# A change to a kernel

A Trainium2 kernel in raw Bass for eight cores. Each change is traced through the code before it is run; then its result is given, and at the end why.

## The inputs

From the reference program:

~~~python
D_MODEL = 1024
BATCH = 4
SEQ = 8192
DEPTH = 1
D_MIX = D_MODEL
D_ATTN = D_MIX // 2
D_SGU = D_MIX - D_ATTN
ATTN_HEADS = 4
ATTN_HEAD_DIM = D_ATTN // (2 * ATTN_HEADS)
ATTN_V_DIM = 2 * ATTN_HEAD_DIM
SGU_GROUPS = 4
SGU_GROUP_DIM = D_SGU // SGU_GROUPS
CHUNK = 128
Q_BLOCK = 128
D_IN = 3 * D_ATTN + 2 * D_SGU
D_FF = -(-8 * D_MODEL // (3 * 256)) * 256
DEEPNORM_ALPHA = (2 * DEPTH) ** 0.25
DEEPNORM_BETA = (8 * DEPTH) ** -0.25
LN_EPS = 1e-5
RMS_EPS = 1e-5
kernel_name = "hymba_diffattn_sgu_deepnorm_adaln"
def setup_inputs(seed: int = 0) -> dict:
    key = jax.random.key(seed)
    ks = jax.random.split(key, 24)
    L, D = DEPTH, D_MODEL
    nrm = lambda k, shape, s: jax.random.normal(k, shape, jnp.float32) * s
    return {
        "x": nrm(ks[0], (BATCH, SEQ, D), 1.0),
        "c": nrm(ks[1], (BATCH, D), 1.0),
        "w_ada": nrm(ks[2], (L, D, 6 * D), 0.1 * D ** -0.5),
        "b_ada": nrm(ks[3], (L, 6 * D), 0.01),
        "w_in": nrm(ks[4], (L, D, D_IN), D ** -0.5),
        "lambda_q1": nrm(ks[5], (L, ATTN_HEAD_DIM), 0.1),
        "lambda_k1": nrm(ks[6], (L, ATTN_HEAD_DIM), 0.1),
        "lambda_q2": nrm(ks[7], (L, ATTN_HEAD_DIM), 0.1),
        "lambda_k2": nrm(ks[8], (L, ATTN_HEAD_DIM), 0.1),
        "subln_g": 1.0 + nrm(ks[9], (L, ATTN_V_DIM), 0.02),
        "sgu_ln_g": 1.0 + nrm(ks[10], (L, D_SGU), 0.02),
        "sgu_ln_b": nrm(ks[11], (L, D_SGU), 0.02),
        "w_spatial": nrm(ks[12], (L, SGU_GROUPS, CHUNK, CHUNK), 0.5 * CHUNK ** -0.5),
        "b_spatial": 1.0 + nrm(ks[13], (L, SGU_GROUPS, CHUNK), 0.1),
        "w_out": nrm(ks[14], (L, D_MIX, D), DEEPNORM_BETA * D_MIX ** -0.5),
        "ln1_g": 1.0 + nrm(ks[15], (L, D), 0.02),
        "ln1_b": nrm(ks[16], (L, D), 0.02),
        "w_gate": nrm(ks[17], (L, D, D_FF), D ** -0.5),
        "w_up": nrm(ks[18], (L, D, D_FF), D ** -0.5),
        "w_down": nrm(ks[19], (L, D_FF, D), DEEPNORM_BETA * D_FF ** -0.5),
        "ln2_g": 1.0 + nrm(ks[20], (L, D), 0.02),
        "ln2_b": nrm(ks[21], (L, D), 0.02),
    }
~~~

## The kernel

This version passes the check below. Parts that the changes do not touch are left out, as marked.

~~~python
import numpy as np
from contextlib import ExitStack
import concourse.bass as bass
import concourse.mybir as mybir
from concourse.bass_utils import run_bass_kernel_spmd
F32 = mybir.dt.float32
BF16 = mybir.dt.bfloat16
AF = mybir.ActivationFunctionType
ALU = mybir.AluOpType
AX = mybir.AxisListType
D = 1024
SEQ = 8192
NB = 4
DIN = 2560
DFF = 2816
NSLOT = 8
ALPHA = float(2.0 ** 0.25)
LAM_INIT = 0.2
LN_EPS = 1e-5
RMS_EPS = 1e-5
NEG = -30000.0
WI_ORDER = (1, 2, 0, 4, 3)
class Chain:
    def __init__(self, sem):
        self.sem = sem
        self.n = 0
    def link(self, instr):
        instr.then_inc(self.sem, 1)
        self.n += 1
        return self.n
    def settle(self, eng):
        if self.n > 0:
            eng.wait_ge(self.sem, self.n)
def after(eng, sem, count):
    if count > 0:
        eng.wait_ge(sem, count)
HALVES = ("k", "v", "q", "a", "g", "p")
EVAC_ACT = ("q", "zv", "zu")
COST = {"k": 4, "v": 4, "q": 4, "a": 4, "g": 4, "p": 4, "zv": 8, "zu": 8, "s": 1, "fin": 1, "t": 2, "mf": 4, "mt": 2, "pad": 8, "ws": 1,
        "d0": 8, "d1": 8, "d2": 6}
PARTS = (0, 1, 2, 5, 3, 4)
# ... lines 42 to 57 left out
BATCHES, ENTRIES = key_runs()
PAIR0 = [sum(b[4] for b in BATCHES[:n]) for n in range(len(BATCHES) + 1)]
FIRST = [min([n for n, b in enumerate(BATCHES) if b[0] == j], default=0) for j in range(NSLOT)]
ENTRY0 = [min(n for n, b in enumerate(BATCHES) if b[5] == en) for en in range(len(ENTRIES))]
ENTRY1 = [max(n for n, b in enumerate(BATCHES) if b[5] == en) for en in range(len(ENTRIES))]
def two(*step):
    return [step + (0,), step + (1,)]
def mod_steps(i):
    return ([("mc", i, kc) for kc in range(8)] + [("mb", i), ("mf", i, 0), ("mf", i, 1)]
            + ([("mt", i)] if PARTS[i] not in (2, 5) else []))
def z_tail(j):
    return ([("zn1", j, tb) for tb in range(4)], [("zn2", j, tb) for tb in range(4)],
            [("s", j, g) for g in range(4)] + [("gost", j)])
def x_steps(j, t, a, b):
    return [("x", j, t, kc) for kc in range(a, b)]
def kvz(j, tail):
    zn1, zn2, sg = tail
    out = x_steps(j, 1, 0, 8) + x_steps(j, 0, 0, 8) if j == 0 else []
    for h in range(4):
        out += two("k", j, 1, h) + (x_steps(j, 0, 2 * h, 2 * h + 2) if j > 0 else [])
    out += [("kst", j, 1)]
    for h in range(4):
        out += two("k", j, 0, h) + zn1[h:h + 1]
    out += [("kst", j, 0)] + ([("lam",), ("ws",), ("lam2",)] if j == 0 else [])
    for tb in range(4):
        out += two("v", j, 1, tb) + zn2[tb:tb + 1]
    out += [("vst", j, 1)]
    for tb in range(4):
        out += two("v", j, 0, tb) + sg[tb:tb + 1]
    out += sg[4:] + [("vst", j, 0)]
    for h in range(4):
        out += two("q", j, h) + (x_steps(j + 1, 1, 2 * h, 2 * h + 2) if j + 1 < NSLOT else [])
    out += [("qst", j)]
    return out + [("zv", j, tb) for tb in range(4)] + [("zu", j, g) for g in range(4)]
def stage_a(j):
    out = []
    for tb in range(4):
        out += two("a", j, tb, 0) + two("a", j, tb, 1) + [("ln1a", j, tb)]
    return out
def stage_t(j):
    return [("t", j, kc) for kc in range(8)]
def stage_gu(j):
    out = []
    for fc in range(22):
        out += two("g", j, fc) + two("p", j, fc)
        if j > 0 and fc < 4:
            out += [("ln2a", j - 1, fc)]
        if j > 0 and 8 <= fc < 12:
            out += [("ln2b", j - 1, fc - 8)]
        if 12 <= fc < 16:
            out += [("xp", j, fc - 12)]
        if j > 0 and 14 <= fc < 18:
            out += [("yst", j - 1, fc - 14)]
            if j + 1 < NSLOT:
                out += [("xl", j + 1, fc - 14)]
    return out
def down(j, g):
    return [("d%d" % part, j, g // 4, g % 4) for part in range(3)]
def stage_dt(j):
    out = []
    for g in range(6):
        out += down(j, g)
        if g == 1 and j + 2 < NSLOT - 1:
            out += [("ml", j + 2)]
        if 1 <= g < 5:
            out += [("ln1b", j + 1, g - 1)]
    return out + stage_t(j + 1) + down(j, 6) + down(j, 7)
def attention(n0, n1):
    out, ends = [], {}
    for n, (j, h, half, i, pairs, en, first, last) in enumerate(BATCHES):
        if last:
            short = j == 0
            for kind, at in (("epb", 1), ("epc", 1), ("epd", 1 if short else 2), ("ep2", 2 if short else 3)):
                ends.setdefault(n + at, []).append((kind, j, h, half))
            if half == 1:
                ends.setdefault(n + (3 if short else 5), []).extend([("fin", j, h), ("mst", j, h)])
    for n in range(n0, n1):
        j, h, half, i, pairs, en, first, last = BATCHES[n]
        out.append([("u", n)] + ends.get(n, []))
        if j + 1 < NSLOT and n == FIRST[j + 1] - 3:
            out[-1].append(("ql", j + 1))
        if last:
            out[-1].append(("ep1", j, h, half))
    return out
def weave(units, fill):
    cost = lambda f: 0 if f[0] in ("zv", "zu") else COST.get(f[0], 0)
    total = sum(cost(f) for f in fill)
    out, given, at = [], 0, 0
    for k, unit in enumerate(units):
        out += unit
        due = total * (k + 1) / len(units)
        if unit[-1][0] == "ep1":
            due += 8
        while at < len(fill) and (given + cost(fill[at]) <= due or cost(fill[at]) == 0 or k == len(units) - 1):
            given += cost(fill[at])
            out.append(fill[at])
            at += 1
    return out
def spread(steps, extra, every):
    out, n = [], 0
    extra = list(extra)
    for s in steps:
        out.append(s)
        if s[0] in HALVES and s[-1] == 1:
            n += 1
            if extra and n % every == 0:
                out.append(extra.pop(0))
    return out + extra
def work_order():
    order = []
    for i in (0, 1):
        order += mod_steps(i)
    none = ([], [], [])
    order += kvz(0, none)
    order += [("ql", 0)]
    first = kvz(1, z_tail(0))
    casts = [("cast", n) for n in range(20)]
    cut = first.index(("vst", 1, 1)) + 1
    order += first[:cut] + [("att",)]
    order += weave(attention(0, 6), spread(first[cut:], casts[:2], 4))
    rest = []
    for j in range(2, NSLOT):
        rest += kvz(j, z_tail(j - 1))
    mods = [s for i in range(2, 6) for s in mod_steps(i)]
    rest = spread(rest, casts[2:], 5)
    rest = spread(rest, mods, 3)
    order += weave(attention(6, 148), rest + [("tr1",)])
    zn1, zn2, sg = z_tail(NSLOT - 1)
    a0 = stage_a(0)
    fill = zn1 + [("pad",)] * 6 + zn2 + a0[:10] + sg[:2] + a0[10:] + sg[2:] + [("ml", 1)]
    fill += [("pad",), ("ln1b", 0, 0), ("ln1b", 0, 1), ("pad",), ("ln1b", 0, 2), ("ln1b", 0, 3), ("pad",)] + stage_t(0) + [("tr2",)]
    for j in range(NSLOT - 1):
        fill += stage_gu(j)
        if j + 1 < NSLOT - 1:
            fill += stage_a(j + 1) + stage_dt(j)
    order += weave(attention(148, len(BATCHES)), fill)
    last = NSLOT - 1
    d = [down(last - 1, g) for g in range(8)]
    order += [("tail",)] + d[0] + [("epb", last, 3, 1), ("epc", last, 3, 1), ("epd", last, 3, 1)] + d[1]
    order += [("ep2", last, 3, 1), ("fin", last, 3), ("mst", last, 3), ("ml", last)] + d[2] + d[3] + stage_a(last) + d[4]
    order += [("ln1b", last, 0), ("ln1b", last, 1)] + d[5] + [("ln1b", last, 2), ("ln1b", last, 3)] + stage_t(last)
    order += d[6] + d[7] + stage_gu(last)
    for g in range(8):
        order += down(last, g)
        if g >= 4:
            order += [("ln2a", last, g - 4)]
        if g >= 5:
            order += [("ln2b", last, g - 5), ("yst", last, g - 5)]
    return order + [("ln2b", last, 3), ("yst", last, 3)]
def group_key(step):
    kind = step[0]
    if kind in HALVES:
        return step[:-1], step[-1] == 0, step[-1] == 1
    if kind in ("d0", "d1", "d2"):
        return ("d",) + step[1:], kind == "d0", kind == "d2"
    if kind in COST and kind != "pad":
        return step, True, True
    return None, False, False
def group_tables(order):
    number, bank, evac, before = {}, {}, {}, {}
    count = {"a": 0, "d": 0}
    holder = {}
    few, many = [6, 7], [6, 7, 0, 1, 2, 3, 4, 5]
    rot, turn = many, 0
    for step in order:
        if step[0] == "att":
            rot, turn = few, 0
        if step[0] == "tail":
            rot, turn = many, 0
            for b in range(6):
                holder.pop(b, None)
        key, begins, ends = group_key(step)
        if key is None:
            continue
        if begins:
            bank[key] = rot[turn % len(rot)]
            turn += 1
            before[key] = holder.get(bank[key])
            holder[bank[key]] = key
        if ends:
            number[key] = len(number) + 1
            by = "a" if (key[0] in EVAC_ACT or (key[0] == "t" and key[2] % 2 == 1)) else "d"
            count[by] += 1
            evac[key] = (by, count[by])
    return number, bank, evac, before
def weight_tiles(order):
    tiles, last = [], {}
    for step in order:
        key, begins, ends = group_key(step)
        if key is None or key[0] not in ("a", "g", "p", "d"):
            continue
        if key[0] == "a":
            use = [("wo", key[1], key[3])]
        elif key[0] == "d":
            use = [("wd", key[1], key[2], int(step[0][1]))]
        else:
            use = [("wg" if key[0] == "g" else "wu", key[1], key[2] // 4)]
        for t in use:
            if t not in last:
                tiles.append(t)
            last[t] = key
    return tiles, last
def build_nc():
    nc = bass.Bass("TRN2", target_bir_lowering=False)
    din = lambda name, shape: nc.dram_tensor(name, shape, F32, kind="ExternalInput").ap()
# ... lines 263 to 285 left out
    y = nc.dram_tensor("y", [NSLOT * 512, D], F32, kind="ExternalOutput").ap()
    scr = lambda name, shape: nc.dram_tensor(name, shape, BF16, kind="Internal").ap()
# ... lines 288 to 295 left out
    bcast = lambda src: src.rearrange("a b -> (a b)").partition_broadcast(128)
    ORDER = work_order()
    NUM, BANK, EVAC, BEFORE = group_tables(ORDER)
    TILES, TILE_END = weight_tiles(ORDER)
    TPOS = {t: i for i, t in enumerate(TILES)}
    NW = 6
    NR = 3
    NB_ = len(BATCHES)
    with ExitStack() as st:
        T = lambda name, shape, dt: st.enter_context(nc.sbuf_tensor(name, shape, dt))
        sem = lambda name: st.enter_context(nc.semaphore(name))
        ident = T("ident", [128, 128], F32)
        identb = T("identb", [128, 128], BF16)
        triB = T("triB", [128, 128], BF16)
        ones_t = T("ones_t", [128, 128], F32)
# ... lines 311 to 315 left out
        cols = T("cols", [128, 6, 8], F32)
# ... lines 317 to 324 left out
        Grow = [T("Grow%d" % i, [128, D], F32) for i in range(2)]
        PT = [T("PT%d" % i, [128, 2, 2, 2, 256], BF16) for i in range(2)]
        QT = [T("QT%d" % i, [128, 4, 512], BF16) for i in range(2)]
# ... lines 328 to 334 left out
        R = T("R", [128, 149504 // 4], F32)
        f32 = lambda at, n: R[:, at // 4:at // 4 + n]
        b16 = lambda at, n: R[:, at // 4:at // 4 + n // 2].bitcast(BF16)
        W = [b16(8192 * i, 4096).rearrange("p (k n) -> p k n", k=8) for i in range(NW)]
        xst = [f32(40960 + 2048 * k, 512) for k in range(8)]
        hT = [b16(57344 + 8192 * t, 4096).rearrange("p (k n) -> p k n", k=8) for t in range(2)]
        Kst = [b16(73728 + 4096 * t, 2048).rearrange("p (h n) -> p h n", h=4) for t in range(2)]
# ... lines 342 to 344 left out
        wch = [f32(98432 + 4096 * i, 1024) for i in range(4)]
        gv = [f32(114816 + 2048 * t, 512) for t in range(4)]
        vn = b16(123008, 2048).rearrange("p (t n) -> p t n", t=4)
        uT = f32(127104, 2048).rearrange("p (g n) -> p g n", g=4)
        goT = b16(135296, 2048).rearrange("p (g n) -> p g n", g=4)
        acc = f32(139392, 1024)
        modrow = f32(143488, 1024)
        wst = [f32(114816 + 8192 * i, 2048) for i in range(2)]
        lamt = f32(131200, 256)
        wspt = f32(132224, 512).rearrange("p (g s) -> p g s", g=4)
        x1 = [[f32(49152 + 16384 * s + 4096 * tb, 1024) for tb in range(4)] for s in range(2)]
        L1G, L1B, L2G, L2B = [f32(81920 + 4096 * i, 1024) for i in range(4)]
        mixT = b16(98304, 4096).rearrange("p (c n) -> p c n", c=8)
        hT2 = b16(106496, 4096).rearrange("p (k n) -> p k n", k=8)
        actT = b16(114688, 22 * 512).rearrange("p (f n) -> p f n", f=22)
        th = [f32(137216 + 2048 * i, 512) for i in range(2)]
        gs = [f32(141312 + 2048 * i, 512) for i in range(2)]
        rt = [f32(145408 + 2048 * i, 512) for i in range(2)]
        pst = st.enter_context(nc.psum_tensor("pst", [128, 8 * 512], F32))
        ps = [pst[:, i * 512:(i + 1) * 512] for i in range(8)]
# ... lines 365 to 380 left out
        lam_sum, lam_exp, lam_rdy, silu_c = sem("lam_sum"), sem("lam_exp"), sem("lam_rdy"), sem("silu_c")
        wch_ld = [sem("wch_ld%d" % b) for b in range(4)]
        brow_ld, mod_used, mod_acc, fold_rdy = sem("brow_ld"), sem("mod_used"), sem("mod_acc"), sem("fold_rdy")
        f_mm, fev_a, fev_d = sem("f_mm"), sem("fev_a"), sem("fev_d")
        x_ld = [sem("x_ld%d" % k) for k in range(8)]
        x_mod = sem("x_mod")
        kst_d, vst_d = [sem("kst_d%d" % t) for t in range(2)], [sem("vst_d%d" % t) for t in range(2)]
# ... lines 388 to 402 left out
        dve_seq, pool_seq = sem("dve_seq"), sem("pool_seq")
        def group_done(e, key):
            e.wait_ge(f_mm, NUM[key])
        def evacuated(e, key):
            by, n = EVAC[key]
            e.wait_ge(fev_a if by == "a" else fev_d, n)
        def bank_free(e, key):
            if BEFORE[key] is not None:
                evacuated(e, BEFORE[key])
        def tile_of(*t):
            return W[TPOS[t] % NW]
        def tile_loaded(e, *t):
            e.wait_ge(w_ld[TPOS[t] % NW], 16 * (TPOS[t] // NW + 1))
        def Oacc(m, tb):
            return ps[4 + m][:, tb * 129:tb * 129 + 129]
        def seen(n, tile):
            j, h, half, i = BATCHES[n][:4]
            d = i + tile - 8 * j
            if d < 0 or d > 3 or d < 2 * half:
                return 0, False
            return d - 2 * half, True
        def sp_program(e):
            e.wait_ge(pool_const, 1)
            e.dma_start(out=cact, in_=ccol).then_inc(ld_ccol, 16)
            def chunk_load(q):
                i, kc = q // 8, q % 8
                after(e, mod_used, q - 3)
                e.dma_start(out=wch[q % 4], in_=w_ada[kc * 128:(kc + 1) * 128, PARTS[i] * 1024:PARTS[i] * 1024 + 1024]).then_inc(wch_ld[q % 4], 16)
            def x_load(tau, kc):
                pos = tau + 1 if tau % 2 == 0 else tau - 1
                after(e, x_mod, 8 * (tau - 1) + kc + 1)
                e.dma_start(out=xst[kc], in_=xT[pos, :, kc * 512:(kc + 1) * 512]).then_inc(x_ld[kc], 16)
            def wi_load(s):
                at = WI_ORDER[s // 2] * 4096 + (s % 2) * 2048
                after(e, wi_rdy, s - 1)
                e.dma_start(out=wst[s % 2], in_=w_in[:, at:at + 2048]).then_inc(wst_ld[s % 2], 16)
            def xr_load(j, tb):
                r0 = j * 512 + tb * 128
                e.dma_start(out=x1[j % 2][tb], in_=xs[r0:r0 + 128, :]).then_inc(xr_ld[j % 2][tb], 16)
            def w_load(i):
# ... lines 443 to 455 left out
                e.dma_start(out=W[i % NW][:, 0:nk, 0:ncol], in_=src.rearrange("p (k n) -> p k n", k=nk)).then_inc(w_ld[i % NW], 16)
            def small_loads():
                e.dma_start(out=lamt, in_=bcast(lam4)).then_inc(ld_lam, 16)
                e.dma_start(out=wspt, in_=w_sp.rearrange("g t s -> t g s")).then_inc(ld_wsp, 16)
                e.dma_start(out=pbias[:, :], in_=pbias_d).then_inc(ld_pbias, 16)
                e.dma_start(out=subg[:, :], in_=bcast(subln_g)).then_inc(ld_subg, 16)
                e.dma_start(out=sgg[:, :], in_=bcast(sgu_g)).then_inc(ld_sg, 16)
                e.dma_start(out=sgb[:, :], in_=bcast(sgu_b)).then_inc(ld_sg, 16)
                e.dma_start(out=bsb[:, :, :].rearrange("p g t -> p (g t)"), in_=bcast(b_sp)).then_inc(ld_sg, 16)
                e.dma_start(out=l1c[:, 0, :], in_=ln1_gc).then_inc(ld_l1c, 16)
                e.dma_start(out=l1c[:, 1, :], in_=ln1_bc).then_inc(ld_l1c, 16)
# ... lines 467 to 473 left out
            for step in ORDER:
                kind = step[0]
                if kind == "mc":
                    q = 8 * step[1] + step[2]
                    if q < 12 or 16 <= q < 44:
                        chunk_load(q + 4)
                    if q in (6, 9):
                        wi_load((q - 6) // 3)
                    if q == 12:
                        for kc in range(8):
                            x_load(0, kc)
                        small_loads()
                        wi_load(2)
                        wi_load(3)
                    if step[2] == 0 and step[1] > 0:
                        e.wait_ge(mod_acc, step[1])
                        e.dma_start(out=brow[0:1, :], in_=b_ada[0:1, PARTS[step[1]] * 1024:PARTS[step[1]] * 1024 + 1024]).then_inc(brow_ld, 16)
                elif kind == "x":
                    j, t, kc = step[1:]
                    tau = 2 * j + 1 - t
                    if tau + 1 < 16:
                        x_load(tau + 1, kc)
                    if tau == 0 and kc == 7:
                        for s in range(4, 10):
                            wi_load(s)
                        for q in range(16, 20):
                            chunk_load(q)
                elif kind == "kst":
                    j, t = step[1], step[2]
                    evacuated(e, ("k", j, t, 3))
                    pos = 2 * j + t
                    e.dma_start(out=KTs[:, :, pos * 512:(pos + 1) * 512], in_=Kst[t][:, :, :]).then_inc(kst_d[t], 16)
                elif kind == "vst":
                    j, t = step[1], step[2]
# ... lines 508 to 515 left out
                elif kind == "ql":
                    j = step[1]
                    e.wait_ge(qst_d, 16 * (j + 1))
                    if j >= 2:
                        e.wait_ge(s_rdy, PAIR0[FIRST[j - 1]])
                    e.dma_start(out=QT[j % 2][:, :, :], in_=Qs[j]).then_inc(q_ld[j % 2], 16)
                elif kind == "gost":
# ... lines 523 to 529 left out
                elif kind == "tr1":
# ... lines 531 to 541 left out
                    for t in range(2):
                        e.wait_ge(kst_d[t], 16 * NSLOT)
                    for tb in range(4):
                        xr_load(0, tb)
# ... lines 546 to 549 left out
                    for t in range(2):
                        e.wait_ge(vst_d[t], 16 * NSLOT)
                    e.wait_ge(qst_d, 16 * NSLOT)
                    for tile_, src in ((L1G, ln1_g), (L1B, ln1_b), (L2G, ln2_g), (L2B, ln2_b)):
                        e.dma_start(out=tile_, in_=bcast(src)).then_inc(lnb_ld, 16)
# ... lines 555 to 577 left out
            for tb in range(4):
                e.wait_ge(y_st[tb], 16 * NSLOT)
        def pe_program(e):
            def scores(n):
                j, h, half, i, pairs, en, first, last = BATCHES[n]
                r = en % NR
                if n == ENTRY0[en]:
                    e.wait_ge(kr_ld[r], 16 * (en // NR + 1))
                if n == FIRST[j]:
                    e.wait_ge(q_ld[j % 2], 16 * (j // 2 + 1))
# ... lines 588 to 605 left out
            def values(n):
                j, h, half, i, pairs, en, first, last = BATCHES[n]
                r = en % NR
                if n == ENTRY0[en]:
                    e.wait_ge(vr_ld[r], 16 * (en // NR + 1))
                if first:
                    after(e, o_free, 8 * j + 2 * h + half)
# ... lines 613 to 624 left out
            for step in ORDER:
# ... lines 626 to 637 left out
                if kind == "att":
                    e.wait_ge(fev_d, n_d)
                    after(e, fev_a, n_a)
                    scores(0)
                    continue
                if kind == "tail":
                    e.wait_ge(p_rdy, PAIR0[NB_])
                    e.wait_ge(o_free, 8 * NSLOT)
                    continue
                if key is None:
                    continue
                if kind == "mf":
                    i, half = step[1], step[2]
                    e.wait_ge(mod_acc, i + 1)
                    ins = e.matmul(out=bk, lhsT=ones_t[:, :], rhs=acc[:, half * 512:(half + 1) * 512], start=True, stop=True)
                elif kind == "ws":
                    e.wait_ge(ws_masked, 1)
                    for g in range(4):
                        ins = e.transpose(out=bk[:, g * 128:(g + 1) * 128], in_=wspt[:, g, :], identity=ident[:, :])
                elif kind == "mt":
                    evacuated(e, ("mf", step[1], 1))
                    for kc in range(8):
                        ins = e.matmul(out=bk[:, kc:kc + 1], lhsT=modrow[0:1, kc * 128:(kc + 1) * 128], rhs=ones_t[0:1, 0:1],
                                       start=(kc == 0), stop=True, skip_group_check=True)
                elif kind == "k":
                    j, t, h, half = step[1:]
                    if (j, t, h, half) == (0, 1, 0, 0):
                        e.wait_ge(wi_rdy, 2)
                    for kc in range(4 * half, 4 * half + 4):
# ... lines 667 to 755 left out
        def act_program(e):
            e.wait_ge(ld_ccol, 16)
            e.activation(out=cact, in_=cact, func=AF.Silu).then_inc(silu_c, 1)
            for s in range(10):
                e.wait_ge(wst_ld[s % 2], 16 * (s // 2 + 1))
                e.activation(out=W[WI_ORDER[s // 2]][:, 4 * (s % 2):4 * (s % 2) + 4, :], in_=wst[s % 2].rearrange("p (k n) -> p k n", k=4),
                             func=AF.Identity).then_inc(wi_rdy, 1)
            stored = 0
            def ring_load(en):
                nonlocal stored
                j, h, c = ENTRIES[en]
                r = en % NR
                if en >= NR:
                    e.wait_ge(pv_done, ENTRY1[en - NR] + 1)
                if c + 1 > stored:
                    stored = c + 1
                    for t in range(2):
                        e.wait_ge(kst_d[t], 16 * stored)
                        e.wait_ge(vst_d[t], 16 * stored)
                e.dma_start(out=Kr[r][:, :], in_=KTs[:, h, c * 1024:(c + 1) * 1024]).then_inc(kr_ld[r], 16)
                e.dma_start(out=Vr[r][:, :, :], in_=Vs[:, h, 8 * c:8 * c + 8, :]).then_inc(vr_ld[r], 16)
            def weights(n):
                j, h, half, i, pairs, en, first, last = BATCHES[n]
                after(e, pv_done, n - 1)
                for pair in range(pairs):
                    g = PAIR0[n] + pair
                    e.wait_ge(s_rdy, g + 1)
                    src = pst[:, 1024 * (g % 2):1024 * (g % 2) + 1024]
                    dst = PT[n % 2][:, pair, :, :, :].rearrange("p m t n -> p (m t n)")
                    if i - 8 * j == 4:
                        e.activation(out=dst, in_=src, func=AF.Exp, bias=pbias[:, j:j + 1], scale=0.125).then_inc(p_rdy, 1)
                    else:
                        e.activation(out=dst, in_=src, func=AF.Exp, scale=0.125).then_inc(p_rdy, 1)
            for step in ORDER:
                kind = step[0]
                key, begins, ends = group_key(step)
                if kind == "lam":
                    e.wait_ge(lam_sum, 1)
                    e.activation(out=lsum[:, 2:4], in_=lsum[:, 0:2], func=AF.Exp).then_inc(lam_exp, 1)
                    e.wait_ge(ld_pbias, 16)
                elif kind == "att":
                    ring_load(0)
                    ring_load(1)
                    weights(0)
                elif kind == "u":
                    n = step[1]
                    if n + 1 < NB_:
                        weights(n + 1)
                    en = BATCHES[n][5]
                    if n == ENTRY0[en] and en + 2 < len(ENTRIES):
                        ring_load(en + 2)
                elif kind == "q" and ends:
                    j, h = step[1], step[2]
                    group_done(e, key)
                    if h == 0:
                        after(e, qst_d, 16 * j)
                    e.activation(out=Qst[:, h, :], in_=ps[BANK[key]], func=AF.Identity).then_inc(fev_a, 1)
                elif kind == "zv":
                    j, tb = step[1:]
                    group_done(e, key)
                    if tb == 0:
                        after(e, go_rdy, 4 * j)
                        if j == 0:
                            e.wait_ge(lam_rdy, 1)
                            e.wait_ge(wi_rdy, 10)
                    e.activation(out=gv[tb], in_=ps[BANK[key]], func=AF.Gelu_apprx_tanh).then_inc(fev_a, 1)
                elif kind == "zu":
                    j, g = step[1:]
                    group_done(e, key)
                    e.activation(out=uT[:, g, :], in_=ps[BANK[key]], func=AF.Gelu_apprx_tanh).then_inc(fev_a, 1)
                elif kind == "t" and step[2] % 2 == 1:
                    j, kc = step[1:]
# ... lines 828 to 830 left out
                    e.activation(out=hT2[:, kc, :], in_=ps[BANK[key]], func=AF.Identity, bias=fold[:, 1, kc:kc + 1],
                                 scale=fold[:, 0, kc:kc + 1]).then_inc(fev_a, 1)
                elif kind == "g" and ends:
                    j, fc = step[1], step[2]
                    group_done(e, key)
                    k = 22 * j + fc
                    if k == 0:
                        e.wait_ge(gost_d, 16 * NSLOT)
                    if k >= 2:
                        evacuated(e, ("g", (k - 2) // 22, (k - 2) % 22))
                    e.activation(out=th[fc % 2], in_=ps[BANK[key]], func=AF.Tanh, scale=0.5).then_inc(th_rdy, 1)
        def dve_program(e):
            seq = Chain(dve_seq)
# ... lines 844 to 848 left out
            for step in ORDER:
                kind = step[0]
                key, begins, ends = group_key(step)
                if kind == "mc":
                    i, kc = step[1:]
                    q = 8 * i + kc
                    e.wait_ge(wch_ld[q % 4], 16 * (q // 4 + 1))
                    if kc == 0:
                        if i > 0:
                            group_done(e, ("mf", i - 1, 1))
                        e.tensor_scalar(out=acc, in0=wch[q % 4], scalar1=cact[:, 0:1], scalar2=None, op0=ALU.mult).then_inc(mod_used, 1)
                    else:
                        e.wait_ge(mod_used, n_used)
                        e.scalar_tensor_tensor(out=acc, in0=wch[q % 4], scalar=cact[:, kc:kc + 1], in1=acc,
                                               op0=ALU.mult, op1=ALU.add).then_inc(mod_used, 1)
                    n_used += 1
                elif kind == "mb":
                    i = step[1]
                    e.wait_ge(brow_ld, 16 * (i + 1))
                    e.wait_ge(mod_used, n_used)
                    e.tensor_tensor(out=acc[0:1, :], in0=acc[0:1, :], in1=brow[0:1, :], op=ALU.add).then_inc(mod_acc, 1)
                elif kind == "mf":
                    i, half = step[1:]
                    part = PARTS[i]
                    group_done(e, key)
                    hs = slice(half * 512, half * 512 + 512)
                    if part in (2, 5):
                        e.tensor_scalar(out=Grow[part // 3][:, hs], in0=ps[BANK[key]], scalar1=1.0, scalar2=None,
                                        op0=ALU.add).then_inc(fev_d, 1)
                    else:
                        e.tensor_scalar(out=modrow[0:1, hs], in0=ps[BANK[key]][0:1, :], scalar1=0.0 if part in (0, 3) else 1.0,
                                        scalar2=None, op0=ALU.add).then_inc(fev_d, 1)
                elif kind == "mt":
                    i = step[1]
                    group_done(e, key)
                    e.tensor_copy(out=cols[:, PARTS[i], :], in_=ps[BANK[key]][:, 0:8]).then_inc(fev_d, 1)
                    if PARTS[i] == 4:
                        evacuated(e, key)
                        e.wait_ge(ld_l1c, 32)
                        seq.link(e.tensor_tensor(out=fold[:, 0, :], in0=cols[:, 4, :], in1=l1c[:, 0, :], op=ALU.mult))
                        seq.link(e.tensor_tensor(out=fold[:, 1, :], in0=cols[:, 4, :], in1=l1c[:, 1, :], op=ALU.mult))
                        seq.settle(e)
                        e.tensor_tensor(out=fold[:, 1, :], in0=fold[:, 1, :], in1=cols[:, 3, :], op=ALU.add).then_inc(fold_rdy, 1)
                elif kind == "lam":
                    e.wait_ge(ld_lam, 16)
# ... lines 894 to 902 left out
                elif kind == "ws":
                    group_done(e, key)
                    e.tensor_copy(out=wsT[:, :, :].rearrange("p g t -> p (g t)"), in_=ps[BANK[key]]).then_inc(fev_d, 1)
                elif kind == "lam2":
                    e.wait_ge(lam_exp, 1)
                    e.scalar_tensor_tensor(out=lamc, in0=lsum[:, 2:3], scalar=LAM_INIT, in1=lsum[:, 3:4],
                                           op0=ALU.add, op1=ALU.subtract).then_inc(lam_rdy, 1)
                elif kind == "x":
                    j, t, kc = step[1:]
# ... lines 912 to 916 left out
                            group_done(e, ("zu", j - 1, 3))
                        else:
                            group_done(e, ("v", j - 1, 1, 3))
                    e.wait_ge(x_ld[kc], 16 * (tau + 1))
                    e.tensor_scalar(out=hT[t][:, kc, :], in0=xst[kc], scalar1=cols[:, 1, kc:kc + 1], scalar2=cols[:, 0, kc:kc + 1],
                                    op0=ALU.mult, op1=ALU.add).then_inc(x_mod, 1)
                elif kind == "k" and ends:
                    j, t, h = step[1:4]
                    group_done(e, key)
                    if h == 0:
                        after(e, kst_d[t], 16 * j)
                    e.tensor_copy(out=Kst[t][:, h, :], in_=ps[BANK[key]]).then_inc(fev_d, 1)
                elif kind == "v" and ends:
                    j, t, tb = step[1:4]
                    group_done(e, key)
                    if tb == 0:
                        after(e, vst_d[t], 16 * j)
                        if j == 0:
                            e.wait_ge(pool_const, 1)
                    e.tensor_copy(out=Vst[t][:, :, tb, 0:128], in_=ps[BANK[key]].rearrange("p (h e) -> p h e", h=4)).then_inc(fev_d, 1)
                elif kind == "zn1":
                    j, tb = step[1:]
# ... lines 939 to 948 left out
                    seq.settle(e)
                    e.tensor_scalar(out=lnsm[:, tb, 0:4], in0=mv[:, :, 1], scalar1=LN_EPS, scalar2=None, op0=ALU.add).then_inc(z_var, 1)
                elif kind == "zn2":
                    j, tb = step[1:]
# ... lines 953 to 961 left out
                elif kind == "s":
                    j, g = step[1:]
                    group_done(e, key)
                    e.tensor_tensor(out=gv[g].rearrange("p (t n) -> p t n", t=4), in0=ps[BANK[key]].rearrange("p (t n) -> p t n", t=4),
                                    in1=bsb[:, g:g + 1, :].to_broadcast([128, 4, 128]), op=ALU.add).then_inc(fev_d, 1)
                    evacuated(e, key)
                    evacuated(e, ("zu", j, g))
# ... lines 969 to 971 left out
                elif kind == "ep1":
                    j, h, half = step[1:]
                    k = 8 * j + 2 * h + half + 1
                    seq.settle(e)
                    e.wait_ge(pv_done, max(n for n, b in enumerate(BATCHES) if b[:3] == (j, h, half)) + 1)
                    for m in range(2):
                        ins = e.tensor_copy(out=Ocp[:, 2 * m:2 * m + 2, :].rearrange("p a e -> p (a e)"), in_=ps[4 + m][:, 0:258])
# ... lines 979 to 993 left out
                elif kind == "epd":
                    seq.settle(e)
                    seq.link(e.reduce_sum(out=ss2, in_=t2b[:, :, :], axis=AX.X))
                    seq.settle(e)
                    e.tensor_scalar(out=rs2, in0=ss2, scalar1=float(128.0 * RMS_EPS), scalar2=None, op0=ALU.add).then_inc(rms_ss, 1)
                elif kind == "ep2":
                    j, h, half = step[1:]
# ... lines 1001 to 1005 left out
                elif kind == "fin":
# ... lines 1007 to 1009 left out
                    if k >= 2:
                        e.wait_ge(mst_d[h % 2], 16 * (k // 2))
                    e.tensor_copy(out=mst[h % 2][:, :], in_=psb[BANK[key]][:, 0:512]).then_inc(fev_d, 1)
                elif kind == "a" and ends:
                    j, tb, dh = step[1:4]
                    buf = x1[j % 2][tb][:, dh * 512:(dh + 1) * 512]
                    group_done(e, key)
                    e.tensor_tensor(out=rt[dh], in0=ps[BANK[key]], in1=Grow[0][:, dh * 512:(dh + 1) * 512], op=ALU.mult).then_inc(fev_d, 1)
                    evacuated(e, key)
                    if dh == 0:
                        e.wait_ge(xr_ld[j % 2][tb], 16 * (j // 2 + 1))
                    seq.link(e.scalar_tensor_tensor(out=buf, in0=buf, scalar=ALPHA, in1=rt[dh], op0=ALU.mult, op1=ALU.add))
                elif kind in ("ln1a", "ln2a"):
# ... lines 1023 to 1031 left out
                    e.tensor_scalar(out=sm[:, 14:15], in0=sm[:, 13:14], scalar1=LN_EPS, scalar2=None,
                                    op0=ALU.add).then_inc(ln2_var if which else ln1_var, 1)
                elif kind in ("ln1b", "ln2b"):
                    j, tb = step[1:]
# ... lines 1036 to 1041 left out
                    e.tensor_scalar(out=buf, in0=buf, scalar1=sm[:, 14:15], scalar2=sm[:, 15:16], op0=ALU.mult,
                                    op1=ALU.add).then_inc(yn_rdy if which else xn_rdy, 1)
                elif kind == "t" and step[2] % 2 == 0:
                    j, kc = step[1:]
# ... lines 1046 to 1048 left out
                    e.tensor_scalar(out=hT2[:, kc, :], in0=ps[BANK[key]], scalar1=fold[:, 0, kc:kc + 1], scalar2=fold[:, 1, kc:kc + 1],
                                    op0=ALU.mult, op1=ALU.add).then_inc(fev_d, 1)
                elif kind == "g" and ends:
                    j, fc = step[1:3]
# ... lines 1053 to 1153 left out
_NC_CACHE = {}
def _core_layout(c):
    b, p = c // 2, c % 2
    own, partner, vis = [], [], []
    for j in range(NSLOT):
        o = 2 * j + ((j & 1) ^ p)
        pr = 4 * j + 1 - o
        own.append(o)
        partner.append(pr)
        vis.append(pr < o)
    return b, own, partner, vis
def tiles_of(w, width):
    k = w.shape[0] // 128
    parts = [w[:, n:n + width].reshape(k, 128, -1).transpose(1, 0, 2).reshape(128, -1) for n in range(0, w.shape[1], width)]
    return np.ascontiguousarray(np.concatenate(parts, axis=1))
# ... lines 1169 to 1186 left out
        order = []
# ... lines 1188 to 1200 left out
def gather_out(results):
    out = np.zeros((NB, SEQ, D), np.float32)
    for core in range(8):
        b, own, partner, vis = _core_layout(core)
        yc = np.asarray(results[core]["y"]).reshape(NSLOT, 512, D)
        ob = out[b].reshape(16, 512, D)
        for j in range(NSLOT):
            ob[own[j]] = yc[j]
    return out
def kernel(**inputs):
    if "nc" not in _NC_CACHE:
        _NC_CACHE["nc"] = build_nc()
    nc = _NC_CACHE["nc"]
    maps = make_in_maps(inputs)
    res = run_bass_kernel_spmd(nc, maps, core_ids=list(range(8)))
    return gather_out(res.results)
~~~

## The check

Each version is built for the chip and then run in the instruction-level simulator with its race detector on. The run must end, and the outputs must be finite and agree with the reference within bounds. A version can fail by a data race, a semaphore race, a deadlock, NaN or inf, wrong values, a read of memory that it has not written, or a refusal by the build. The simulator fills memory that was never written with NaN and refuses most reads of bytes that still belong to an earlier tile. The race detector takes semaphore waits and drains, with what follows from them, as order. Queue order serves between TensorE's matmuls and transposes, except in the row-tile case below; on another engine it does not order a compute instruction's write after an earlier compute instruction's read, whatever the distance. It also counts as data races, when nothing orders them, two engines on one PSUM bank and 32-partition quadrant, reads included; two matmuls from different row tiles of one tiling mode into one bank and quadrant; and two Pool instructions in which different Q7 cores both read or both write the same 16 partitions, the cores being counted from each operand's start partition. A wait on an engine's compute instruction covers its earlier compute instructions. Most reads of SBUF or PSUM bytes last written under another tensor's name are refused, padding included.

## Change 1, to the kernel above

~~~diff
--- before.py
+++ after.py
@@ -63,8 +63,8 @@
 def two(*step):
     return [step + (0,), step + (1,)]
 def mod_steps(i):
-    return ([("mc", i, kc) for kc in range(8)] + [("mb", i), ("mf", i, 0), ("mf", i, 1)]
-            + ([("mt", i)] if PARTS[i] not in (2, 5) else []))
+    return ([("mc", i, kc) for kc in range(8)] + [("mb", i)]
+            + ([("mf", i, 0), ("mf", i, 1)] if PARTS[i] in (2, 5) else [("mt", i)]))
 def z_tail(j):
     return ([("zn1", j, tb) for tb in range(4)], [("zn2", j, tb) for tb in range(4)],
             [("s", j, g) for g in range(4)] + [("gost", j)])
@@ -72,22 +72,22 @@
     return [("x", j, t, kc) for kc in range(a, b)]
 def kvz(j, tail):
     zn1, zn2, sg = tail
-    out = x_steps(j, 1, 0, 8) + x_steps(j, 0, 0, 8) if j == 0 else []
+    out = x_steps(j, 1, 0, 8) if j == 0 else []
     for h in range(4):
-        out += two("k", j, 1, h) + (x_steps(j, 0, 2 * h, 2 * h + 2) if j > 0 else [])
+        out += two("k", j, 1, h) + x_steps(j, 0, 2 * h, 2 * h + 2)
     out += [("kst", j, 1)]
     for h in range(4):
         out += two("k", j, 0, h) + zn1[h:h + 1]
-    out += [("kst", j, 0)] + ([("lam",), ("ws",), ("lam2",)] if j == 0 else [])
+    out += [("kst", j, 0)]
     for tb in range(4):
         out += two("v", j, 1, tb) + zn2[tb:tb + 1]
     out += [("vst", j, 1)]
     for tb in range(4):
-        out += two("v", j, 0, tb) + sg[tb:tb + 1]
-    out += sg[4:] + [("vst", j, 0)]
+        out += two("v", j, 0, tb) + (x_steps(j + 1, 1, 2 * tb, 2 * tb + 2) if j + 1 < NSLOT else [])
+    out += [("vst", j, 0)]
     for h in range(4):
-        out += two("q", j, h) + (x_steps(j + 1, 1, 2 * h, 2 * h + 2) if j + 1 < NSLOT else [])
-    out += [("qst", j)]
+        out += sg[h:h + 1] + two("q", j, h)
+    out += sg[4:] + [("qst", j)]
     return out + [("zv", j, tb) for tb in range(4)] + [("zu", j, g) for g in range(4)]
 def stage_a(j):
     out = []
@@ -96,6 +96,12 @@
     return out
 def stage_t(j):
     return [("t", j, kc) for kc in range(8)]
+def down_and_t(j):
+    t, d = stage_t(j + 1), down(j, 6) + down(j, 7)
+    out = []
+    for k in range(6):
+        out += [t[k], d[k]]
+    return out + t[6:]
 def stage_gu(j):
     out = []
     for fc in range(22):
@@ -121,7 +127,7 @@
             out += [("ml", j + 2)]
         if 1 <= g < 5:
             out += [("ln1b", j + 1, g - 1)]
-    return out + stage_t(j + 1) + down(j, 6) + down(j, 7)
+    return out + down_and_t(j)
 def attention(n0, n1):
     out, ends = [], {}
     for n, (j, h, half, i, pairs, en, first, last) in enumerate(BATCHES):
@@ -134,8 +140,6 @@
     for n in range(n0, n1):
         j, h, half, i, pairs, en, first, last = BATCHES[n]
         out.append([("u", n)] + ends.get(n, []))
-        if j + 1 < NSLOT and n == FIRST[j + 1] - 3:
-            out[-1].append(("ql", j + 1))
         if last:
             out[-1].append(("ep1", j, h, half))
     return out
@@ -169,7 +173,7 @@
         order += mod_steps(i)
     none = ([], [], [])
     order += kvz(0, none)
-    order += [("ql", 0)]
+    order += [("ql", 0), ("ring",), ("lam",), ("ws",), ("lam2",)]
     first = kvz(1, z_tail(0))
     casts = [("cast", n) for n in range(20)]
     cut = first.index(("vst", 1, 1)) + 1
@@ -184,8 +188,9 @@
     order += weave(attention(6, 148), rest + [("tr1",)])
     zn1, zn2, sg = z_tail(NSLOT - 1)
     a0 = stage_a(0)
-    fill = zn1 + [("pad",)] * 6 + zn2 + a0[:10] + sg[:2] + a0[10:] + sg[2:] + [("ml", 1)]
-    fill += [("pad",), ("ln1b", 0, 0), ("ln1b", 0, 1), ("pad",), ("ln1b", 0, 2), ("ln1b", 0, 3), ("pad",)] + stage_t(0) + [("tr2",)]
+    fill = zn1 + [("pad",)] * 6 + zn2 + a0 + [("ml", 1)] + sg[:2]
+    fill += [("pad",), ("ln1b", 0, 0), ("ln1b", 0, 1)] + sg[2:4] + [("pad",), ("ln1b", 0, 2), ("ln1b", 0, 3)] + sg[4:] + [("pad",)]
+    fill += stage_t(0) + [("tr2",)]
     for j in range(NSLOT - 1):
         fill += stage_gu(j)
         if j + 1 < NSLOT - 1:
@@ -195,15 +200,18 @@
     d = [down(last - 1, g) for g in range(8)]
     order += [("tail",)] + d[0] + [("epb", last, 3, 1), ("epc", last, 3, 1), ("epd", last, 3, 1)] + d[1]
     order += [("ep2", last, 3, 1), ("fin", last, 3), ("mst", last, 3), ("ml", last)] + d[2] + d[3] + stage_a(last) + d[4]
-    order += [("ln1b", last, 0), ("ln1b", last, 1)] + d[5] + [("ln1b", last, 2), ("ln1b", last, 3)] + stage_t(last)
-    order += d[6] + d[7] + stage_gu(last)
+    order += [("ln1b", last, 0), ("ln1b", last, 1)] + d[5] + [("ln1b", last, 2), ("ln1b", last, 3)]
+    order += down_and_t(last - 1) + stage_gu(last)
     for g in range(8):
         order += down(last, g)
         if g >= 4:
             order += [("ln2a", last, g - 4)]
         if g >= 5:
             order += [("ln2b", last, g - 5), ("yst", last, g - 5)]
-    return order + [("ln2b", last, 3), ("yst", last, 3)]
+    order += [("ln2b", last, 3), ("yst", last, 3)]
+    for j in range(1, NSLOT):
+        order.insert(max(order.index(("qst", j)), order.index(("u", FIRST[j - 1] + 2))) + 1, ("ql", j))
+    return order
 def group_key(step):
     kind = step[0]
     if kind in HALVES:
@@ -213,30 +221,36 @@
     if kind in COST and kind != "pad":
         return step, True, True
     return None, False, False
+def by_act(key):
+    return key[0] in EVAC_ACT or (key[0] == "t" and key[2] % 2 == 1) or (key[0] == "k" and key[2] == 0)
 def group_tables(order):
     number, bank, evac, before = {}, {}, {}, {}
     count = {"a": 0, "d": 0}
-    holder = {}
+    holder, open_ = {}, set()
     few, many = [6, 7], [6, 7, 0, 1, 2, 3, 4, 5]
-    rot, turn = many, 0
+    rot = list(many)
     for step in order:
         if step[0] == "att":
-            rot, turn = few, 0
+            rot = list(few)
         if step[0] == "tail":
-            rot, turn = many, 0
+            rot = list(many)
             for b in range(6):
                 holder.pop(b, None)
         key, begins, ends = group_key(step)
         if key is None:
             continue
         if begins:
-            bank[key] = rot[turn % len(rot)]
-            turn += 1
-            before[key] = holder.get(bank[key])
-            holder[bank[key]] = key
+            b = [x for x in rot if x not in open_][0]
+            rot.remove(b)
+            rot.append(b)
+            bank[key] = b
+            open_.add(b)
+            before[key] = holder.get(b)
+            holder[b] = key
         if ends:
+            open_.discard(bank[key])
             number[key] = len(number) + 1
-            by = "a" if (key[0] in EVAC_ACT or (key[0] == "t" and key[2] % 2 == 1)) else "d"
+            by = "a" if by_act(key) else "d"
             count[by] += 1
             evac[key] = (by, count[by])
     return number, bank, evac, before
@@ -299,7 +313,7 @@
     TILES, TILE_END = weight_tiles(ORDER)
     TPOS = {t: i for i, t in enumerate(TILES)}
     NW = 6
-    NR = 3
+    NR = 4
     NB_ = len(BATCHES)
     with ExitStack() as st:
         T = lambda name, shape, dt: st.enter_context(nc.sbuf_tensor(name, shape, dt))
@@ -348,10 +362,9 @@
         uT = f32(127104, 2048).rearrange("p (g n) -> p g n", g=4)
         goT = b16(135296, 2048).rearrange("p (g n) -> p g n", g=4)
         acc = f32(139392, 1024)
-        modrow = f32(143488, 1024)
         wst = [f32(114816 + 8192 * i, 2048) for i in range(2)]
-        lamt = f32(131200, 256)
-        wspt = f32(132224, 512).rearrange("p (g s) -> p g s", g=4)
+        lamt = f32(135296, 256)
+        wspt = f32(136320, 512).rearrange("p (g s) -> p g s", g=4)
         x1 = [[f32(49152 + 16384 * s + 4096 * tb, 1024) for tb in range(4)] for s in range(2)]
         L1G, L1B, L2G, L2B = [f32(81920 + 4096 * i, 1024) for i in range(4)]
         mixT = b16(98304, 4096).rearrange("p (c n) -> p c n", c=8)
@@ -477,12 +490,11 @@
                     q = 8 * step[1] + step[2]
                     if q < 12 or 16 <= q < 44:
                         chunk_load(q + 4)
-                    if q in (6, 9):
-                        wi_load((q - 6) // 3)
-                    if q == 12:
+                    if q in (8, 10):
+                        wi_load((q - 8) // 2)
+                    if q == 11:
                         for kc in range(8):
                             x_load(0, kc)
-                        small_loads()
                         wi_load(2)
                         wi_load(3)
                     if step[2] == 0 and step[1] > 0:
@@ -494,6 +506,7 @@
                     if tau + 1 < 16:
                         x_load(tau + 1, kc)
                     if tau == 0 and kc == 7:
+                        small_loads()
                         for s in range(4, 10):
                             wi_load(s)
                         for q in range(16, 20):
@@ -655,9 +668,9 @@
                     for g in range(4):
                         ins = e.transpose(out=bk[:, g * 128:(g + 1) * 128], in_=wspt[:, g, :], identity=ident[:, :])
                 elif kind == "mt":
-                    evacuated(e, ("mf", step[1], 1))
+                    e.wait_ge(mod_acc, step[1] + 1)
                     for kc in range(8):
-                        ins = e.matmul(out=bk[:, kc:kc + 1], lhsT=modrow[0:1, kc * 128:(kc + 1) * 128], rhs=ones_t[0:1, 0:1],
+                        ins = e.matmul(out=bk[:, kc:kc + 1], lhsT=acc[:, kc * 128:(kc + 1) * 128], rhs=ones_t[:, 0:1],
                                        start=(kc == 0), stop=True, skip_group_check=True)
                 elif kind == "k":
                     j, t, h, half = step[1:]
@@ -793,17 +806,24 @@
                     e.wait_ge(lam_sum, 1)
                     e.activation(out=lsum[:, 2:4], in_=lsum[:, 0:2], func=AF.Exp).then_inc(lam_exp, 1)
                     e.wait_ge(ld_pbias, 16)
+                elif kind == "ring":
+                    for en in range(NR - 1):
+                        ring_load(en)
                 elif kind == "att":
-                    ring_load(0)
-                    ring_load(1)
                     weights(0)
+                elif kind == "k" and ends and by_act(key):
+                    j, t, h = step[1:4]
+                    group_done(e, key)
+                    if h == 0:
+                        after(e, kst_d[t], 16 * j)
+                    e.activation(out=Kst[t][:, h, :], in_=ps[BANK[key]], func=AF.Identity).then_inc(fev_a, 1)
                 elif kind == "u":
                     n = step[1]
                     if n + 1 < NB_:
                         weights(n + 1)
                     en = BATCHES[n][5]
-                    if n == ENTRY0[en] and en + 2 < len(ENTRIES):
-                        ring_load(en + 2)
+                    if n == ENTRY0[en] and en + NR - 1 < len(ENTRIES):
+                        ring_load(en + NR - 1)
                 elif kind == "q" and ends:
                     j, h = step[1], step[2]
                     group_done(e, key)
@@ -816,7 +836,6 @@
                     if tb == 0:
                         after(e, go_rdy, 4 * j)
                         if j == 0:
-                            e.wait_ge(lam_rdy, 1)
                             e.wait_ge(wi_rdy, 10)
                     e.activation(out=gv[tb], in_=ps[BANK[key]], func=AF.Gelu_apprx_tanh).then_inc(fev_a, 1)
                 elif kind == "zu":
@@ -855,7 +874,7 @@
                     e.wait_ge(wch_ld[q % 4], 16 * (q // 4 + 1))
                     if kc == 0:
                         if i > 0:
-                            group_done(e, ("mf", i - 1, 1))
+                            group_done(e, ("mf", i - 1, 1) if PARTS[i - 1] in (2, 5) else ("mt", i - 1))
                         e.tensor_scalar(out=acc, in0=wch[q % 4], scalar1=cact[:, 0:1], scalar2=None, op0=ALU.mult).then_inc(mod_used, 1)
                     else:
                         e.wait_ge(mod_used, n_used)
@@ -869,19 +888,15 @@
                     e.tensor_tensor(out=acc[0:1, :], in0=acc[0:1, :], in1=brow[0:1, :], op=ALU.add).then_inc(mod_acc, 1)
                 elif kind == "mf":
                     i, half = step[1:]
-                    part = PARTS[i]
                     group_done(e, key)
                     hs = slice(half * 512, half * 512 + 512)
-                    if part in (2, 5):
-                        e.tensor_scalar(out=Grow[part // 3][:, hs], in0=ps[BANK[key]], scalar1=1.0, scalar2=None,
-                                        op0=ALU.add).then_inc(fev_d, 1)
-                    else:
-                        e.tensor_scalar(out=modrow[0:1, hs], in0=ps[BANK[key]][0:1, :], scalar1=0.0 if part in (0, 3) else 1.0,
-                                        scalar2=None, op0=ALU.add).then_inc(fev_d, 1)
+                    e.tensor_scalar(out=Grow[PARTS[i] // 3][:, hs], in0=ps[BANK[key]], scalar1=1.0, scalar2=None,
+                                    op0=ALU.add).then_inc(fev_d, 1)
                 elif kind == "mt":
                     i = step[1]
                     group_done(e, key)
-                    e.tensor_copy(out=cols[:, PARTS[i], :], in_=ps[BANK[key]][:, 0:8]).then_inc(fev_d, 1)
+                    e.tensor_scalar(out=cols[:, PARTS[i], :], in0=ps[BANK[key]][:, 0:8], scalar1=0.0 if PARTS[i] in (0, 3) else 1.0,
+                                    scalar2=None, op0=ALU.add).then_inc(fev_d, 1)
                     if PARTS[i] == 4:
                         evacuated(e, key)
                         e.wait_ge(ld_l1c, 32)
@@ -920,7 +935,7 @@
                     e.wait_ge(x_ld[kc], 16 * (tau + 1))
                     e.tensor_scalar(out=hT[t][:, kc, :], in0=xst[kc], scalar1=cols[:, 1, kc:kc + 1], scalar2=cols[:, 0, kc:kc + 1],
                                     op0=ALU.mult, op1=ALU.add).then_inc(x_mod, 1)
-                elif kind == "k" and ends:
+                elif kind == "k" and ends and not by_act(key):
                     j, t, h = step[1:4]
                     group_done(e, key)
                     if h == 0:
~~~

### Trace

1. Hunks in order.
- `mod_steps`: parts 0, 1, 3, 4 lose `mf`, keep `mt`; parts 2, 5 keep two `mf`.
- `kvz`: `x(0,0)` goes into `k(0,1)`, `x(j+1,1)` into `v(j,0)`, `s` before each `q`, `gost` before `qst`; `lam`/`ws`/`lam2` leave.
- `down_and_t`: transposes of slot j+1 alternate with parts of `d` groups 6 and 7 (banks, `f_mm`).
- `ql(1..7)` is inserted after both `qst(j)` and `u(FIRST[j-1]+2)`.
- Head: `ring`, `lam`, `ws`, `lam2` follow `ql(0)`. Fill: `a0`, `ml 1`, then `s(7)`.
- `group_tables`: least recently used closed bank; `by_act` sends `k` with t=0 to ScalarE (`fev_a`).
- `NR` 3 to 4: Kr, Vr, `kr_ld`, `vr_ld`.
- `modrow` goes; `lamt` and `wspt` move to 135296 and 136320.
- SP: `wi_load` at q 8, 10, 11; `x_load(0)` at 11; `small_loads` after `x` tau 0.
- PE `mt` reads `acc`; DVE `mt` adds the constant; the `acc` overwrite waits on `mf` or `mt`.
- ACT: ring loads of NR-1 entries, K evacuation, no `lam_rdy` wait.

2. `mt` arithmetic. `lhsT=acc[:, kc*128:...]` is [128,128], `rhs=ones_t[:, 0:1]` is [128,1]; the product sums 128 partitions into column kc. `mb` added `brow` to row 0 only, so bias enters once. This is the sum `mf` formed, and the DVE then adds 0 for parts 0, 3 and 1 otherwise. Only kc=0 starts. Its flag clears the bank's bits over four quadrants, so kc=1..7 find their columns clear and overwrite, as the Trainium skill's PSUM page states. A VectorE PSUM read into fp32 `cols` is legal.

3. Is `acc` rewritten while PE reads it? For i=1, kc=0 the DVE waits `("mt", 0)`; for i=3 it waits `("mf", 2, 1)`, PARTS[2]=2; for i=5, `("mt", 4)`. Each is the last reader. PE waits `mod_acc` i+1, which follows `mb`. `ones_t` before the first `mt`: `mod_acc` rests on `wch_ld`, and SP issued those loads after `pool_const`. Closed.

4. SP head. q=8 issues chunk 12 (`mod_used` 9) and `wi_load(0)`; q=10 `wi_load(1)`; q=11 chunk 15, x loads, `wi_load(2)` and `(3)` after `wi_rdy` 1 and 2. ACT casts those before its loop without needing later SP work except s=4..9, issued at tau 0, kc 7. That needs `x_mod` 8, hence only `mt(0)`, `mt(1)` and the x loads. PE's `k(0,1)` needs `wi_rdy` 2. No cycle.

5. x order. tau must be issued 0, 1, 2, ...: `x(0,1)`, then `x(0,0)` in `k(0,1)`, `x(1,1)` in `v(0,0)`, `x(1,0)` in `k(1,1)`; last are 14 and 15. The counts in `x_load` hold. hT[1] is overwritten in `v(j,0)`; the printed wait `("v", j - 1, 1, 3)` names the last t=1 group, earlier in the order. hT[0] still waits on `zu`. The selecting condition is left out, but the readers fit only that pairing.

6. New home of `lamt` and `wspt`: bytes 135296..136320 and 136320..138368, inside `goT` (135296..139392), below `acc`. Could `s(0)` overwrite them too soon? `s(0)` waits its own group, later than `ws` in `f_mm`, so the transposes are done. `lamt` is read before `lam_sum`; DVE's `lam2` waits `lam_exp`, which follows `lam_sum`. The removed `lam_rdy` wait guarded `uT` (127104..135296), which no longer overlaps. `wi_rdy` 10 still guards `wst` under `gv`. `lamc` is covered later by any DVE completion wait. `ld_pbias` is still waited on in `lam`, before `att`.

7. K on ScalarE. The key `("k", j, 0, h)` has key[2]=0, so ACT copies it and DVE's branch is excluded. Both walk ORDER, so `fev_a` counts match. SP's `kst` waits h=3 through `evacuated`; at h=0 ACT waits `kst_d[0]` 16*j, so one store is in flight. Bank reuse goes through `BEFORE`. How `n_a` at `att` is formed is left out.

8. Banks. From `att` to `tail` only 6 and 7 serve. In `down_and_t`: t0 closes on one, d0 opens say 7, t1 and t2 take 6, d2 closes 7, t3 follows. Can `fin` meet two open groups? Only HALVES and `d` stay open across steps, one at a time; `spread` inserts after a closing half, and `t`, `fin`, `mt` are atomic. One bank is always available. d6 ends after t2, and `number` is assigned at ends, so `group_done` counts fit. t2 waits t1's evacuation, which ACT reaches without d6. Separate banks keep start flags apart.

9. Ring depth. `ring` loads entries 0..2; slot 0 has only c=0, with four heads, so `kst_d` and `vst_d` 16 suffice, stored in `kvz(0)`. At `ENTRY0[en]` entry en+3 waits `pv_done` of entry en-1, as before. Does the earlier load reach a chunk not yet stored? With two halves of two batches (up to four key tiles each) a head of slot 0 takes four, so c=1 appears at entry 4 at the earliest, loaded at u(4). `key_runs` is left out; this count follows from PT's shape and the `i - 8 * j == 4` case.

10. Is `vst(1,0)` before u(4)? Fill after the cut costs v 32, s 4, q 32: 68 over six units. Due after u(0): 11.3, u(1): 22.7 plus 8 for `ep1`, u(2): 34. All of v(1,0), 32, and the zero-cost `vst` are placed by the end of the fill after u(2). So ACT's wait for 32 is met by work earlier in the order. For slot 2, `vst` falls near u(22), and the first need is some entries before u(48). Later slots have more room.

11. `ql(j)`: `s_rdy` PAIR0[FIRST[j-1]] covers all of slot j-2, the previous user of QT[j%2], and the insertion follows u(FIRST[j-1]+2). SP blocks on nothing behind it. `qst(7)` is before u(148), far before FIRST[7].

12. Space: Kr and Vr grow by one slot, about 4.1 KiB per partition if each holds 1024 and 8 x 129 bf16. Several tensors are left out, so the total cannot be formed.

13. Moved `s(7)` and `gost(7)` precede `stage_t(0)` and `tr2`; ACT's first `g` waits `gost_d` 128 before `th` covers `goT`. `ml(1)` comes after all `a(0)`. The late `mt(5)` can trail `zu(7)` but stays before `tr1`; `th` over `acc` follows later PE groups.

14. Weighing: no printed line yields a failure. The riskiest access is the first ring load of chunk 1, at u(4) at the earliest, closed by `vst(1,0)` falling after u(2). Residual doubt lies in unseen lines (space, `n_a`, `pool_program`). A pass is expected.

Verdict before the run: it passes the check (chance of passing: 80 in 100).

### Result

The version passed the check. It also gave the right result on a Trainium2 chip.

## Why change 1 passed

A near version deadlocked:

~~~text
DeadlockException: Deadlock detected!
simulate(): machine quiescent with 5 timeline(s) still parked — deadlock:
  Core 0: SP waits for an instruction of its own.
  Core 0: SP is stuck at I-35546 (EventSemaphore, just before kernel.py:533): qst_d (Sem142) is 32 and must be >= 48. SP I-35580 (DMACopy, kernel.py:527) would add 16, but comes 34 instructions after this wait, on the same engine; 5 more instructions would add to it.
  Core 0: PE is stuck at I-1877 (EventSemaphore, just before kernel.py:631): o_free (Sem162) is 11 and must be >= 12. DVE I-30025 (TensorCopy, kernel.py:992) would add 1, but comes 7 instructions after I-30018, where DVE is stuck; 52 more instructions would add to it.
[cut]
~~~

From that version to this one:

~~~diff
--- before.py
+++ after.py
@@ -141,6 +141,4 @@
         j, h, half, i, pairs, en, first, last = BATCHES[n]
         out.append([("u", n)] + ends.get(n, []))
-        if j + 1 < NSLOT and n == (FIRST[j] + 2 if j > 0 else FIRST[1] - 3):
-            out[-1].append(("ql", j + 1))
         if last:
             out[-1].append(("ep1", j, h, half))
@@ -211,5 +209,8 @@
         if g >= 5:
             order += [("ln2b", last, g - 5), ("yst", last, g - 5)]
-    return order + [("ln2b", last, 3), ("yst", last, 3)]
+    order += [("ln2b", last, 3), ("yst", last, 3)]
+    for j in range(1, NSLOT):
+        order.insert(max(order.index(("qst", j)), order.index(("u", FIRST[j - 1] + 2))) + 1, ("ql", j))
+    return order
 def group_key(step):
     kind = step[0]
~~~

The place that broke in the near version was the reload of Q, because SP both issues the `Qs` stores and waits for them. For `ql`, SP executes `e.wait_ge(qst_d, 16 * (j + 1))`. If `("ql", j)` stands before `("qst", j)` in `ORDER`, SP waits for a store it would issue later.

The near version placed `ql(j + 1)` at `FIRST[j] + 2` for j > 0, without regard to `qst(j + 1)`. Its message fits `("ql", 2)`, placed at `FIRST[1] + 2`: 16 * (2 + 1) = 48 was needed, `qst_d` stood at 32, and the first DMACopy that would add 16 came 34 instructions later on SP itself. PE's `o_free` wait for 12 is 8*1 + 2*2 + 0, so slot 1 was running. DVE was parked too; its wait is cut.

Here `order.insert(max(order.index(("qst", j)), order.index(("u", FIRST[j - 1] + 2))) + 1, ("ql", j))` puts each reload after its store's step. The second index puts it after the step of the third batch of slot j-1. The wait `s_rdy >= PAIR0[FIRST[j - 1]]`, which guards the QT buffer for j >= 2, counts only the scores of the slots before j-1, and ACT already uses the last of these at `u(FIRST[j - 1] - 2)`, earlier in the order. The kernel before the change placed `ql(j + 1)` at `FIRST[j + 1] - 3`, much later than `FIRST[j] + 2`. The rule, that a queue cannot pass a wait which only its own later instruction meets, comes from the code and the message.

The trace in hindsight. The forecast was right. Step 11 decided it: step 1 had noted the insertion after both `qst(j)` and `u(FIRST[j-1]+2)`, and step 11 tested the QT reuse and concluded that SP blocks on nothing behind it. It did not write out the `qst_d` count, 16*(j+1), where the near version stuck. Step 14 named the chunk 1 load as riskiest instead.

Step 12 has a slip in its number: 1024 and 8 x 129 bf16 values are 2048 + 2064 = 4112 bytes, which is 4.0 KiB and not 4.1. Steps 9 and 10 rest on left-out `key_runs`: whether c=1 comes already at entry 4 is left open, though the 68 units of fill and `vst(1,0)` after u(2) recount correctly. Step 7's `n_a`, step 5's hidden condition and step 12's total were left open; the pass settles them for this build.

To carry over. When a reload is moved earlier in a shared step order, check that the store it waits for stands before it on the same queue for every slot, as well as that its buffer is free.
